# A change to a kernel

A Trainium2 kernel in raw Bass. Each change is traced through the code before it is run; then its result is given, and at the end why.

## The inputs

From the reference program:

~~~python
D_MODEL = 1024
BATCH = 1
SEQ = 1024
DEPTH = 1
CHUNK = 64
HEAD_DIM = 64
D_MIX = D_MODEL
DA = 3 * D_MIX // 8
DC = D_MIX // 4
DB = D_MIX - DA - DC
HA = DA // HEAD_DIM
HB = DB // HEAD_DIM
CONV_K = 4
LORA_W = 64
LORA_A = 64
LORA_G = 128
LORA_V = 32
RWKV_SIZES = (DB, DB, DB, LORA_W, LORA_A, LORA_G)
RWKV_COLS = sum(RWKV_SIZES)
S5_GC = 16
S5_G = DC // S5_GC
S5_P = 64
IN_SIZES = (DA, DA, DA, HA, HA, RWKV_COLS, DC)
IN_COLS = sum(IN_SIZES)
N_GROUPS = 4
EXPERTS_PER_GROUP = 8
N_EXPERTS = N_GROUPS * EXPERTS_PER_GROUP
TOP_K = 2
D_EXPERT = D_MODEL // 2
ROW_BLOCK = 128
NORM_EPS = 1e-6
HEAD_NORM_EPS = 1e-5
RWKV_GN_EPS = 64e-5
L2_EPS = 1e-12
IN_SPLITS = [int(s) for s in np.cumsum(IN_SIZES)[:-1]]
RWKV_SPLITS = [int(s) for s in np.cumsum(RWKV_SIZES)[:-1]]
kernel_name = 'hybrid_mlstm_rwkv7_s5_hmoe_adaln'
~~~

The reference program's inputs, by name, type and shape:

~~~text
x: float32 [1, 1024, 1024]
c: float32 [1, 1024]
ada_w: float32 [1, 1024, 6144]
ada_b: float32 [1, 6144]
norm_mix: float32 [1, 1024]
norm_ffn: float32 [1, 1024]
norm_final: float32 [1024]
w_in: float32 [1, 1024, 2828]
w_out: float32 [1, 1024, 1024]
mlstm_conv_w: float32 [1, 4, 384]
mlstm_conv_b: float32 [1, 384]
mlstm_w_q: float32 [1, 6, 64, 64]
mlstm_w_k: float32 [1, 6, 64, 64]
mlstm_b_i: float32 [1, 6]
mlstm_b_f: float32 [1, 6]
mlstm_norm_w: float32 [1, 384]
rwkv_mu: float32 [1, 1408]
rwkv_w0: float32 [1, 384]
rwkv_w_up: float32 [1, 64, 384]
rwkv_a0: float32 [1, 384]
rwkv_a_up: float32 [1, 64, 384]
rwkv_g_up: float32 [1, 128, 384]
rwkv_k_k: float32 [1, 384]
rwkv_k_a: float32 [1, 384]
rwkv_r_k: float32 [1, 6, 64]
rwkv_ln_w: float32 [1, 384]
rwkv_ln_b: float32 [1, 384]
rwkv_v0: float32 [0, 384]
rwkv_v_dn: float32 [0, 384, 32]
rwkv_v_up: float32 [0, 32, 384]
s5_a_re: float32 [1, 16, 64]
s5_a_im: float32 [1, 16, 64]
s5_log_dt: float32 [1, 16]
s5_b_re: float32 [1, 16, 64, 16]
s5_b_im: float32 [1, 16, 64, 16]
s5_c_re: float32 [1, 16, 16, 64]
s5_c_im: float32 [1, 16, 16, 64]
s5_d: float32 [1, 256]
s5_glu_w: float32 [1, 256, 256]
s5_glu_b: float32 [1, 256]
moe_w_rg: float32 [1, 1024, 4]
moe_b_rg: float32 [1, 4]
moe_w_re: float32 [1, 1024, 32]
moe_b_re: float32 [1, 32]
moe_w1: float32 [1, 32, 1024, 512]
moe_w3: float32 [1, 32, 1024, 512]
moe_w2: float32 [1, 32, 512, 1024]
~~~

## The kernel

This version passes the check below. Parts that the changes do not touch are left out, as marked.

~~~python
from contextlib import ExitStack, contextmanager
import numpy as np
import concourse.bass as bass
from concourse import mybir
F32 = mybir.dt.float32
I32 = mybir.dt.int32
ALU = mybir.AluOpType
ACT = mybir.ActivationFunctionType
AX = mybir.AxisListType
P = 128
D = 1024
S = 1024
KT = D // P
NT = S // P
# ... lines 15 to 25 left out
NG, EPG, NE = 4, 8, 32
DE = 512
UT = 32
UPB = (3, 2)
UPR = sum(UPB)
ROWS = UT * UPR
HALF_E = (NE - 2) // 2
MAX_EXTRA = 23
NV = 2 + HALF_E + MAX_EXTRA
NBLK = 2 * (HALF_E + MAX_EXTRA)
ROUTE_COLS = 2 * P + NG + NE + ROWS + NV + 2 * NT + (NE - 2) + NBLK + 1
# ... lines 37 to 42 stand in the diff
PB_AT = W13_STEP - 3 * (1 + S)
BIG = 1.0e30
NORM_EPS, HEAD_EPS, GN_EPS = 1e-6, 1e-5, 64e-5
RWKV_DECAY = -0.5 * float(np.exp(-0.5))
COLS = {}
# ... lines 48 to 55 left out
class Chain:
    def __init__(self, eng, sem):
        self.eng, self.sem, self.n = eng, sem, 0
    def add(self, ins):
        ins.then_inc(self.sem, 1)
        self.n += 1
    def sync(self):
        if self.n:
            self.eng.wait_ge(self.sem, self.n)
    def link(self, ins):
        self.add(ins)
        self.sync()
@contextmanager
def phase_semaphores(nc):
    taken = []
    def sem(name):
        taken.append(nc.alloc_semaphore(name))
        return taken[-1]
    yield sem
    nc.clear_and_free_semaphores(taken)
    nc.all_engine_barrier()
# ... lines 77 to 87 left out
def phase_norm1(nc, t, io):
    ps, hT = t["ps"], t["hT"]
    with ExitStack() as ctx:
        sb = lambda n, s, d=F32: ctx.enter_context(nc.sbuf_tensor(n, s, d))
        sem = ctx.enter_context(phase_semaphores(nc))
# ... lines 93 to 97 left out
        ss = sb("n1_ss", [P, NT])
# ... lines 99 to 102 left out
        sums_ready, var_ready, root_ready = sem("n1_sums"), sem("n1_var"), sem("n1_root")
        h_ready, tr_done, tr_taken = sem("n1_h_ready"), sem("n1_tr_done"), sem("n1_tr_taken")
        row_done, row_taken = sem("n1_row_done"), sem("n1_row_taken")
        mod_done, mod_ready, dve_c = sem("n1_mod_done"), sem("n1_mod_ready"), sem("n1_dve")
# ... lines 107 to 110 left out
        with nc.Block() as block:
            @block.sync
            def _(sp):
                sp.dma_start(t["cols"][:, :], io["cols"]).then_inc(const_in, 16)
                sp.dma_start(t["ident"][:, :], io["ident"]).then_inc(const_in, 16)
                for n in range(4):
                    sp.dma_start(xs[:, 2 * n:2 * n + 2, :], x[:, 2 * n:2 * n + 2, :]).then_inc(x_in[n], 16)
                for n in BY_HALF:
                    sp.dma_start(w[:, n, :, :], ada[:, :, n * 512:(n + 1) * 512]).then_inc(w_in[n], 16)
                for b in range(2):
                    load_w_in(sp, io, t, b)
            @block.gpsimd
            def _(pool):
                nc.gpsimd.memset(t["cond"][:, :, :], 0.0).then_inc(padded, 1)
                nc.gpsimd.memset(t["ones"][:, :], 1.0).then_inc(padded, 1)
            @block.scalar
            def _(act):
# ... lines 128 to 131 left out
                def take(i):
                    for half in range(2):
                        g = 2 * i + half
                        act.wait_ge(tr_done, g + 1)
                        A(hT[:, 4 * half:4 * half + 4, i * P:(i + 1) * P],
                          ps[4 + g % 4][:, :].rearrange("p (k n) -> p k n", k=4), ACT.Copy).then_inc(tr_taken, 1)
                for n in range(4):
                    act.wait_ge(x_in[n], 16)
                    for i in (2 * n, 2 * n + 1):
                        if i:
                            act.wait_ge(sums_ready, i)
                        A(junk[:, :], xs[:, i, :], ACT.Square, accum_out=ss[:, i:i + 1]).then_inc(sums_ready, 1)
                    act.wait_ge(var_ready, n + 1)
                    A(rstd[:, 2 * n:2 * n + 2], ss[:, 2 * n:2 * n + 2], ACT.Sqrt).then_inc(root_ready, 1)
# ... lines 146 to 156 left out
            def _(dve):
# ... lines 158 to 162 left out
                for n in range(4):
                    pair = slice(2 * n, 2 * n + 2)
                    dve.wait_ge(sums_ready, 2 * n + 2)
                    V.tensor_scalar(ss[:, pair], ss[:, pair], 1.0 / D, NORM_EPS, ALU.mult, ALU.add).then_inc(var_ready, 1)
# ... lines 167 to 217 left out
def phase_a(nc, t, io):
    ps = t["ps"]
    with ExitStack() as ctx:
        sb = lambda n, s, d=F32: ctx.enter_context(nc.sbuf_tensor(n, s, d))
        sem = ctx.enter_context(phase_semaphores(nc))
        ring = t["ring"]
# ... lines 224 to 252 left out
        x_ready, y_done, y_taken = sem("pa_x_ready"), sem("pa_y_done"), sem("pa_y_taken")
        yt_done, yt_taken, dve_c = sem("pa_yt_done"), sem("pa_yt_taken"), sem("pa_dve")
# ... lines 255 to 259 left out
        with nc.Block() as block:
            @block.sync
            def _(sp):
                sp.dma_start(braw[:, :, :, :], io["s5_bc"]).then_inc(small_in, 16)
                sp.dma_start(gluw[:, :, :], io["glu_w"].rearrange("o (k p) n -> p (o k) n", p=P)).then_inc(small_in, 16)
                sp.wait_ge(u_done, J5)
                load_w_in(sp, io, t, 2)
                sp.wait_ge(proj_done, 2 * tiles_to(1))
                load_w_in(sp, io, t, 3)
                sp.wait_ge(k_ready, 1)
                sp.wait_ge(pads, 3)
                for j in range(J5):
                    sp.dma_start(tz[j * GC:(j + 1) * GC, :, j * GC:], kt[:, :, 0:P - j * GC]).then_inc(tz_in, 16)
                for b in (4, 5):
                    sp.wait_ge(proj_done, 2 * tiles_to(b - 2))
                    load_w_in(sp, io, t, b)
            @block.gpsimd
            def _(pool):
                nc.gpsimd.memset(t["pB"][:, :, 0:1], 0.0).then_inc(pads, 1)
                nc.gpsimd.memset(xb[:, :, :, 0:1], 0.0).then_inc(pads, 1)
                nc.gpsimd.memset(tz[:, :, :], 0.0).then_inc(pads, 1)
            @block.scalar
            def _(act):
# ... lines 283 to 289 left out
                for j in range(J5):
                    act.wait_ge(u_done, j + 1)
                    A(um[:, :, j, :], ps[j % 2][:, 0:DC].rearrange("p (g c) -> p g c", g=G5), ACT.Copy).then_inc(u_taken, 1)
                for b in range(4):
                    act.wait_ge(us_done, b + 1)
                    A(us[:, 4 * b:4 * b + 4, :].rearrange("p g m -> p (g m)"), ps[2 + b][:, :], ACT.Copy).then_inc(us_taken, 1)
                for mt in range(len(tiles)):
                    for half in range(2):
                        g = 2 * mt + half
                        act.wait_ge(proj_done, g + 1)
                        A(t["pB"][:, mt, 1 + half * 512:1 + (half + 1) * 512], ps[g % 2][:, :], ACT.Copy).then_inc(proj_taken, 1)
# ... lines 301 to 338 left out
            def _(dve):
# ... lines 340 to 441 left out
                diag = tmp[0:GC, 0, 0:G5 * GC].rearrange("p (g c) -> p g c", g=G5)
# ... lines 443 to 476 left out
            def _(pe):
                mm, tr, ident = nc.tensor.matmul, nc.tensor.transpose, t["ident"][:, :]
# ... lines 479 to 564 left out
def phase_b(nc, t, io):
    ps = t["ps"]
    pB, at, bt, bonus, ec = t["pB"], t["a_til"], t["b_hat"], t["bonus"], t["chunk_decay"]
    with ExitStack() as ctx:
        sb = lambda n, s, d=F32: ctx.enter_context(nc.sbuf_tensor(n, s, d, side="right"))
        sem = ctx.enter_context(phase_semaphores(nc))
        ring = t["ring"]
# ... lines 572 to 582 left out
        kk_ready, sq_ready, ss_done, ss_taken, root = (sem("pb_kk"), sem("pb_sq"), sem("pb_ss_done"),
                                                       sem("pb_ss_taken"), sem("pb_root"))
        rk_ready, bon_done, bon_taken, q_free = sem("pb_rk"), sem("pb_bon_done"), sem("pb_bon_taken"), sem("pb_q_free")
        dve_c = sem("pb_dve")
# ... lines 587 to 589 left out
        with nc.Block() as block:
            @block.sync
            def _(sp):
                load_w_in(sp, io, t, 6)
                sp.dma_start(lora[:, :], io["lora"]).then_inc(small_in, 16)
                sp.dma_start(cst[:, :], io["rwkv_cst"]).then_inc(small_in, 16)
                sp.wait_ge(proj_done, n_cm)
                load_w_in(sp, io, t, 7)
            @block.gpsimd
            def _(pool):
                nc.gpsimd.memset(blank[:, :], 0.0).then_inc(blank_ready, 1)
                nc.gpsimd.memset(t["qk"][:, :, 0:CONV_K - 1], 0.0)
                nc.gpsimd.memset(t["seg64"][:, :], 1.0).then_inc(seg_ready, 1)
                pool.wait_ge(seg_ready, 1)
                nc.gpsimd.memset(t["seg64"][:, 0::HD], 0.0).then_inc(seg_ready, 1)
# ... lines 605 to 708 left out
            def _(pe):
# ... lines 710 to 741 left out
                def ss(q):
# ... lines 743 to 764 left out
def phase_c(nc, t, io):
    ps = t["ps"]
    pB, at, bt = t["pB"], t["a_til"], t["b_hat"]
    with ExitStack() as ctx:
        sb = lambda n, s, d=F32: ctx.enter_context(nc.sbuf_tensor(n, s, d, side="right"))
        sem = ctx.enter_context(phase_semaphores(nc))
# ... lines 771 to 805 left out
        var_ready, root = sem("pc_var"), sem("pc_root")
        o_ready, ot_done, ot_taken = sem("pc_o_ready"), sem("pc_ot_done"), sem("pc_ot_taken")
        ada_in, ada_used, mod_taken = [sem("pc_ada_in0"), sem("pc_ada_in1")], sem("pc_ada_used"), sem("pc_mod_taken")
        row_ready, cols_done = sem("pc_ada_row_ready"), sem("pc_ada_cols")
        dve_c, pool_c = sem("pc_dve"), sem("pc_pool")
# ... lines 811 to 816 left out
        sum_bank = lambda h: ps[h]
# ... lines 818 to 826 left out
        with nc.Block() as block:
            @block.sync
            def _(sp):
                sp.dma_start(msk[:, :], io["rwkv_masks"]).then_inc(small_in, 16)
                sp.dma_start(rows[:, :, :], io["rows_rwkv"].rearrange("p (a n) -> p a n", a=2)).then_inc(small_in, 16)
                sp.dma_start(gup[:, :], io["g_up"]).then_inc(small_in, 16)
                weights = io["ada_w"].rearrange("o (k p) n -> p (o k) n", p=P)
                for b in range(NB):
                    if b >= 2:
                        sp.wait_ge(ada_used, b - 1)
                    c0 = 2 * D + b * 256
                    sp.dma_start(ada[:, b % 2, :, :], weights[:, :, c0:c0 + 256]).then_inc(ada_in[b % 2], 16)
                sp.dma_start(t["pd_cst"][:, :], io["mlstm_cst"]).then_inc(t["pd_small_in"], 16)
                sp.dma_start(t["pd_wqk"][:, :, :, :], io["wqk"]).then_inc(t["pd_small_in"], 16)
                sp.dma_start(t["pd_nw"][:, :], io["rows_mlstm"]).then_inc(t["pd_small_in"], 16)
            @block.gpsimd
            def _(pool):
                nc.gpsimd.memset(st[:, :, :], 0.0).then_inc(zeroed, 1)
                ch = Chain(pool, pool_c)
                G = nc.gpsimd
                qk = t["qk"]
                for q in range(QA):
                    for b in reversed(range(S // CB)):
                        x = lambda j: qk[:, q, b * CB + j:b * CB + j + CB]
                        cw = lambda j: col(t, "conv_w", q * CONV_K + j)
                        ch.link(G.tensor_scalar(cv[:, 0, :], x(0), cw(0), col(t, "conv_b", q), ALU.mult, ALU.add))
                        for j in range(1, CONV_K):
                            ch.link(G.tensor_scalar(cv[:, 1, :], x(j), cw(j), None, ALU.mult))
                            o_ = x(CONV_K - 1) if j == CONV_K - 1 else cv[:, 0, :]
                            ch.link(G.tensor_tensor(o_, cv[:, 0, :], cv[:, 1, :], ALU.add))
# ... lines 857 to 981 left out
                def add(i, s, h):
                    hs = slice(3 * h, 3 * h + 3)
                    if s == 1:
                        dve.wait_ge(x_init, i + 1)
                    else:
                        dve.wait_ge(added[h], NAD * i + AD[s])
                    dve.wait_ge(st_done[h], NST * i + s + 1)
                    V.tensor_tensor(X[:, i % 2, hs, :], X[:, i % 2, hs, :], heads3(sum_bank(h)), ALU.add
                                    ).then_inc(added[h], 1)
# ... lines 991 to 1023 left out
                    ch.add(V.tensor_copy(id2[chunk_rows[c], :], t["ident"][chunk_rows[c], chunk_rows[c]]))
# ... lines 1025 to 1073 left out
            def _(pe):
                mm, tr = nc.tensor.matmul, nc.tensor.transpose
# ... lines 1076 to 1270 left out
def phase_d(nc, t, io):
    ps = t["ps"]
# ... lines 1273 to 1278 left out
    with ExitStack() as ctx:
        sb = lambda n, s, d=F32: ctx.enter_context(nc.sbuf_tensor(n, s, d, side="right"))
        sem = ctx.enter_context(phase_semaphores(nc))
# ... lines 1282 to 1313 left out
        var_ready, root, y_late = sem("pd_var"), sem("pd_root"), sem("pd_y_late")
        o_ready, mean_ready, dev_ready, sq_ready, factor_ready = (sem("pd_o"), sem("pd_mean"), sem("pd_dev"), sem("pd_sq"),
                                                                  sem("pd_factor"))
        dve_c, pool_c = sem("pd_dve"), sem("pd_pool")
# ... lines 1318 to 1331 left out
        LAST_PARTS = range(LOOP_PARTS[-1][-1] + 1, 2 * NT)
# ... lines 1333 to 1340 left out
        with nc.Block() as block:
            @block.sync
            def _(sp):
                sp.dma_start(w_part, io["w_out"].rearrange("o (k p) n -> p (o k) n", p=P)[:, 6:KT, :]).then_inc(parts_at, 16)
                sp.wait_ge(mod_row, 1)
                sp.dma_start(io["mod_rows"], mrow[:, :]).then_inc(mod_out, 16)
                sp.wait_ge(mod_out, 16)
                row_of = lambda lo, hi: io["mod_rows"][lo:hi, :].rearrange("(o r) n -> o (r n)", o=1)
                for a in range(3):
                    sp.dma_start(t["mod2"][:, a, :], row_of(a * KT, a * KT + KT).broadcast_to([P, D])).then_inc(mod_in, 16)
                for g in range(4):
                    sp.dma_start(t["gate2"][UT * g:UT * g + UT, :],
                                 row_of(3 * KT + 2 * g, 3 * KT + 2 * g + 2).broadcast_to([UT, D // 4])).then_inc(mod_in, 16)
                sp.wait_ge(m_ready, 1)
                sp.dma_start(m_rows, M[:, :]).then_inc(m_out, 16)
                sp.wait_ge(m_out, 16)
                for i in range(NT):
                    src = m_rows[i * HA:(i + 1) * HA, :].rearrange("(o h) n -> o (h n)", o=1).broadcast_to([P, HA * P])
                    if i >= 4:
                        sp.wait_ge(e_ready, HA * (i - 3))
                    sp.dma_start(Mb[:, i % 4, :, :].rearrange("p h n -> p (h n)"), src).then_inc(mb_in[i], 16)
                sp.dma_start(t["wout_lo"][:, :, :], io["w_out"].rearrange("o (k p) n -> p (o k) n", p=P)[:, 0:3, :]
                             ).then_inc(t["wout_lo_in"], 16)
                sp.wait_ge(mod_in, 112)
# ... lines 1365 to 1405 left out
            def _(act):
# ... lines 1407 to 1468 left out
                late = list(LAST_PARTS)
# ... lines 1470 to 1474 left out
            def _(dve):
# ... lines 1476 to 1533 left out
                def variance(g):
                    m = mom[:, 2, tiles(g), :]
                    ch.sync()
                    V.tensor_scalar(m, m, 4.0 * HEAD_EPS, None, ALU.add).then_inc(var_ready, 1)
                def factor(g):
                    n = tiles(g)
                    dve.wait_ge(root, g + 1)
                    ch.link(V.reciprocal(mom[:, 3, n, :], mom[:, 2, n, :]))
                    V.tensor_tensor(mom[:, 3, n, :], mom[:, 3, n, :], mom[:, 0, n, :], ALU.mult).then_inc(factor_ready, 1)
                def output(i):
# ... lines 1544 to 1548 left out
                    dve.wait_ge(o_ready, 1)
# ... lines 1550 to 1592 left out
                V.scalar_tensor_tensor(ov, ov, 1.0, nw[:, :].unsqueeze(1).broadcast_to([P, NT, DA]), ALU.add, ALU.mult
                                       ).then_inc(o_ready, 1)
# ... lines 1595 to 1619 left out
            def _(pe):
                mm, tr = nc.tensor.matmul, nc.tensor.transpose
                ident = t["ident"]
# ... lines 1623 to 1695 left out
                tr(ps[7][0:4 * KT, 0:P], t["mod_cols"][:, :], ident[:, :]).then_inc(mod_turned, 1)
# ... lines 1697 to 1709 left out
                mm(ps[1][0:G, P:P + NT], pair_rows, mp[:, 0:NT], start=True, stop=True).then_inc(mp_done, 1)
# ... lines 1711 to 1739 left out
                late = list(LAST_PARTS)
# ... lines 1741 to 1763 left out
def load_w2(eng, io, t, u, expert):
    eng.dma_start(w2_slot(t, u), io["moe_w2"][bass.ds(expert, 1), :, :].rearrange("e p n -> (e p) n")).then_inc(t["w2_in"][u], 16)
def gather_rows(pool, io, t, u, lo, n, index, landed):
    pool.indirect_dma_start(out=t["xg"][lo:lo + n, u, :], out_offset=None, in_=io["h2"],
                            in_offset=bass.IndirectOffsetOnAxis(ap=index, axis=0), bounds_check=S - 1, oob_is_err=False
                            ).then_inc(landed, 16)
def phase_e(nc, t, io):
    ps = t["ps"]
    mod, x1 = t["mod2"], t["x1"]
    with ExitStack() as ctx:
        sb = lambda n, s, d=F32: ctx.enter_context(nc.sbuf_tensor(n, s, d, side="right"))
        sem = ctx.enter_context(phase_semaphores(nc))
        wr = sb("pe_wr", [P, KT, NG + NE])
        br = sb("pe_br", [P, NG + NE])
        diag = sb("pe_diag", [P, 2, 512])
# ... lines 1779 to 1784 left out
        ss = sb("pe_ss", [P, 3, NT])
        lg = sb("pe_lg", [P, NT, NG + NE])
        R = sb("pe_R", [P, 8, NT])
        g4 = sb("pe_g4", [P, 3, NT, NG])
        e32 = sb("pe_e32", [P, 6, NT, NE])
        place = sb("pe_place", [P, 3, 2 * NT])
        cum = sb("pe_cum", [P, NT + 1, NE])
        cb = sb("pe_cb", [P, 9, NE])
# ... lines 1793 to 1798 stand in the diff
        early_ready, early_done, early_tab = sem("pe_early_ready"), sem("pe_early_done"), sem("pe_early_tab")
        early = sb("pe_early", [P, 2, NT])
        held_ready, row_of_blocks = sem("pe_held_ready"), sem("pe_row_of_blocks")
        mix_done, x1_ready, mix_taken = sem("pe_mix_done"), sem("pe_x1_ready"), sem("pe_mix_taken")
        sq, var_ready, root, h2_ready = sem("pe_sq"), sem("pe_var"), sem("pe_root"), sem("pe_h2_ready")
# ... lines 1804 to 1806 left out
        cum_ready, rank_done, dve_c = sem("pe_cum"), sem("pe_rank"), sem("pe_dve")
# ... lines 1808 to 1820 left out
        with nc.Block() as block:
# ... lines 1822 to 1846 left out
            def _(pool):
                ch = Chain(pool, pool_c)
                nc.gpsimd.memset(t["xg"][:, :, :], 0.0).then_inc(rows_blank, 1)
                for i in range(NT):
                    ch.link(nc.gpsimd.tensor_tensor(x1[:, i, :], x1[:, i, :], mod[:, 0, :], ALU.mult))
                    pool.wait_ge(x_in[i], 16)
                    nc.gpsimd.tensor_tensor(x1[:, i, :], x1[:, i, :], xr[:, i % 3, :], ALU.add).then_inc(u_ready, 1)
                pool.wait_ge(early_tab, 1)
                pool.wait_ge(rows_blank, 1)
                for u in range(2):
                    pool.wait_ge(h2_out[u], 16 * (NT // 2))
                for u in range(2):
                    gather_rows(nc.gpsimd, io, t, u, 0, UT * UPB[0], t["tab"][0:UT * UPB[0], 0, u:u + 1], t["x_in"][u])
            @block.scalar
            def _(act):
                A = nc.scalar.activation
                for i in range(NT + 2):
                    if 1 <= i <= NT:
                        act.wait_ge(var_ready, i)
                        A(ss[:, 1, i - 1:i], ss[:, 1, i - 1:i], ACT.Sqrt).then_inc(root, 1)
                    if i < NT:
                        act.wait_ge(x1_ready, i + 1)
                        if i:
                            act.wait_ge(sq, i)
                        A(tmp[:, 1, :], x1[:, i, :], ACT.Square, accum_out=ss[:, 0, i:i + 1]).then_inc(sq, 1)
                    if i >= 2:
                        for g in range(2):
                            act.wait_ge(t_done, 2 * (i - 2) + g + 1)
                            if i >= 4:
                                act.wait_ge(lg_done, i - 3)
                            A(hT[:, (i - 2) % 2, 4 * g:4 * g + 4, :], ps[4 + g][:, :].rearrange("p (k n) -> p k n", k=4),
                              ACT.Copy).then_inc(t_taken, 1)
                act.wait_ge(x_ready, 1)
                A(g4[:, 1, :, :], g4[:, 1, :, :], ACT.Exp).then_inc(x_done, 1)
                A(R[:, 5, :], R[:, 5, :], ACT.Exp).then_inc(x_done, 1)
            @block.vector
            def _(dve):
# ... lines 1884 to 1931 left out
                def variance(i):
                    dve.wait_ge(sq, i + 1)
                    V.tensor_scalar(ss[:, 1, i:i + 1], ss[:, 0, i:i + 1], 1.0 / D, NORM_EPS, ALU.mult, ALU.add
                                    ).then_inc(var_ready, 1)
                def normed(i):
                    dve.wait_ge(root, i + 1)
# ... lines 1938 to 1950 left out
                for i in range(NT):
# ... lines 1952 to 1956 left out
                    dve.sem_inc(x1_ready, 1)
# ... lines 1958 to 1970 left out
                dve.sem_inc(cum_ready, 1)
                dve.sem_inc(x_ready, 1)
                dve.wait_ge(rank_done, 1)
                cnt = ps[1][:, 0:NE]
                many, rank, room, start, more, extra, extra_end, shift, turn_ = (cb[:, k, :] for k in range(9))
# ... lines 1976 to 1992 left out
                V.tensor_scalar(t["tab"][:, 0, 0:2], ps[4][0:UT * UPB[0], 0:2], float(S), None, ALU.add).then_inc(early_tab, 1)
# ... lines 1994 to 2017 left out
                pos, round_, slot = (place[:, k, :] for k in range(3))
# ... lines 2019 to 2025 left out
                for k in range(2):
                    V.tensor_tensor(hot_slot[k], slot_no.unsqueeze(1).broadcast_to([P, NT, ROWS]),
                                    slot[:, k * NT:k * NT + NT].unsqueeze(2).broadcast_to([P, NT, ROWS]), ALU.is_equal
                                    ).then_inc(hot_ready, 1)
# ... lines 2030 to 2033 left out
                                               ALU.add, ALU.mult))
                ch.add(V.tensor_reduce(held_by[ranked, :], match[ranked, rest], AX.X, ALU.add))
# ... lines 2036 to 2046 stand in the diff
                                           ALU.add))
                V.tensor_scalar(t["tab"][0:UT, 2, :], ps[7][0:UT, 0:NV], float(S), None, ALU.add).then_inc(tab_ready, 1)
# ... lines 2049 to 2052 left out
                ch.link(V.reciprocal(R[:, 1, :], R[:, 1, :]))
# ... lines 2054 to 2058 left out
            def _(pe):
# ... lines 2060 to 2096 left out
                        nc.tensor.matmul(ps[3][:, :], t["ident"][:, :], cst[:, 0:512], start=True, stop=True)
# ... lines 2098 to 2130 left out
                for a in range(2 * NT):
                    k, i = divmod(a, NT)
                    if i == 0:
                        pe.wait_ge(hot_ready, k + 1)
                    for bank, n in ((2, slice(UT, ROWS)), (7, slice(0, UT))):
                        last = nc.tensor.matmul(ps[bank][0:n.stop - n.start, 0:NV], hot_slot[k][:, i, n], hot_round[:, a, :],
# ... lines 2137 to 2139 left out
                nc.tensor.matmul(ps[3][0:1, 0:NBLK], held_by[:, :], to_blocks, start=True, stop=True).then_inc(row_of_blocks, 1)
def phase_moe(nc, t, io):
    ps = t["ps"]
# ... lines 2143 to 2148 stand in the diff
        t["third"] = sb("mo_third", [P, W13 + KF * D])
        token_id = sb("mo_token", [UT * UPB[1], 3], I32)
        xT = sb("mo_xT", [P, 2, KT, UT * UPB[0]])
        th = sb("mo_th", [P, UPB[0], P])
        hh = sb("mo_hh", [P, UPB[0], P])
        hhT = sb("mo_hhT", [P, UPB[0], KF, UT])
        yb = sb("mo_y", [UT * UPB[0], 2, D])
# ... lines 2156 to 2162 stand in the diff
        s_done, y_taken, dve_c = sem("mo_s_done"), sem("mo_y_taken"), sem("mo_dve")
        ident, blk, xg = t["ident"], t["blk"], t["xg"]
# ... lines 2165 to 2175 stand in the diff
                self.w, self.w_loads, self.low, self.x_at = w, w_loads, low, x_at
            def h(self, i):
                return ps[h_banks[self.u][i]][:, 0:2 * P].rearrange("p (c n) -> p c n", c=2)
        def first_blocks():
            return [Block(u, u, UPB[0], UPB[0] * u, UPB[0] * u, UPR * u, 1, u, 1, 0, 0) for u in range(2)]
        def round_blocks(r):
            third = isinstance(r, int) and r == 0
            return [Block(2 * r + 2 + u, u, UPB[u], FIRST + UPR * r + UPB[0] * u, UPB[0] * u,
# ... lines 2184 to 2187 left out
        with nc.Block() as block:
            @block.sync
            def _(sp):
                def expert(r, u):
                    return sp.value_load(blk[0:1, bass.ds(2 * r + u, 1)], min_val=0, max_val=NE - 1)
                def first_weights(r, u, freed_by, through):
# ... lines 2194 to 2197 left out
                    sp.wait_ge(f_done, through)
# ... lines 2199 to 2209 left out
                first_weights(1, 0, 1, FIRST)
                second_weights(0, 1, UPB[0])
                second_weights(1, 0, FIRST)
                first_weights(1, 1, 3, FIRST + UPR)
                with sp.Fori(0, n - 1) as r0:
                    r = r0 + 1
                    first_weights(r + 1, 0, 2 * r + 2, FIRST + UPR * r + UPB[0])
                    second_weights(r, 1, FIRST + UPR * r)
# ... lines 2218 to 2230 stand in the diff
                    rows = UT * UPB[1]
                    pool.wait_ge(t_done, 2 * (2 * r + u) + 2)
                    if u == 0:
                        nc.gpsimd.tensor_copy(token_id[0:UT, 2:3], t["tab"][0:UT, 2, bass.ds(r + 2, 1)]).then_inc(token_ready, 1)
                    nc.gpsimd.tensor_copy(token_id[0:rows, u:u + 1], t["tab"][0:rows, u, bass.ds(r + 2, 1)]).then_inc(token_ready, 1)
                    pool.wait_ge(token_ready, 3 * r + u + 2)
                    pool.sem_inc(held, 1)
# ... lines 2238 to 2240 left out
                def store(x):
                    for i in range(x.units):
                        pool.wait_ge(y_taken, x.n + i + 1)
                        pool.sem_inc(held, 1)
# ... lines 2245 to 2262 left out
                with pool.Fori(0, n) as r:
                    round_(r + 1, round_blocks(r))
                round_(n + 1, round_blocks(n), more=1)
# ... lines 2266 to 2278 stand in the diff
                    act.wait_ge(t_done, 2 * x.b + g + 1)
                    A(xT[:, x.u, 4 * g:4 * g + 4, 0:n], x_bank[:, 0:4 * n].rearrange("p (k n) -> p k n", k=4),
                      ACT.Copy).then_inc(t_taken, 1)
                def step(x, p=None, nxt=None):
# ... lines 2283 to 2287 left out
                    for i in range(x.units):
                        act.wait_ge(f_done, x.n + i + 1)
# ... lines 2290 to 2299 left out
                step(x[1], x[0], nxt=round_blocks(0)[0])
                round_(0, x)
                with act.Fori(0, n - 1) as r:
# ... lines 2303 to 2308 stand in the diff
                def swiglu(x, i):
                    dst, h = hh[:, i, :], x.h(i)
                    dve.wait_ge(tanh_done, x.n + i + 1)
                    V.scalar_tensor_tensor(dst, th[:, i, :], 1.0, h[:, 0, :], ALU.add, ALU.mult).then_inc(dve_c, 1)
                    dve.wait_ge(dve_c, x.n + i + 1)
                    V.tensor_tensor(dst, dst, h[:, 1, :], ALU.mult).then_inc(hh_ready, 1)
                def result(x, i, first=False, last=None):
# ... lines 2316 to 2318 left out
                    bank = y_bank if last is None else end_banks[last % 2]
# ... lines 2320 to 2323 left out
                    last_op.then_inc(y_taken, 1)
# ... lines 2325 to 2340 left out
                step(x[1], x[0], first=True)
                round_(0, x, first=True)
# ... lines 2343 to 2351 stand in the diff
                def tokens(x, g):
                    if g == 0:
# ... lines 2354 to 2358 left out
                    pe.sem_inc(x_held, 1)
                    rows = UT * UPB[0]
                    for k in range(4):
                        last = tr(x_bank[:, k * rows:(k + 1) * rows], xg[0:rows, x.u, 4 * g + k::KT], ident[0:rows, 0:rows])
                    last.then_inc(t_done, 1)
                def products(x, i, c):
                    for k in range(KPC * c, KPC * c + KPC):
                        for j in range(KF):
                            last = mm(x.h(i)[32 * j:32 * j + 32, :, :], xT[:, x.u, k, x.x_at + UT * i:x.x_at + UT * i + UT],
                                      w13[x.w][:, k, :, j * P:(j + 1) * P], start=(k == 0), stop=(k == KT - 1))
                    return last
# ... lines 2370 to 2376 stand in the diff
                    if last:
                        pe.wait_ge(y_taken, x.n + i - 1)
                    elif i or not isinstance(x.n, int) or x.n:
                        pe.wait_ge(y_taken, x.n + i)
# ... lines 2381 to 2388 left out
                def step(x, p=None, nxt=None, free=None, end=False):
                    pe.wait_ge(t_taken, 2 * x.b + 2)
                    for c in range(CHUNKS):
                        pe.wait_ge(w13_in[x.w][c], 16 * x.w_loads)
                        for i in range(x.units):
# ... lines 2394 to 2396 left out
                            if c == CHUNKS - 1:
                                last.then_inc(f_done, 1)
# ... lines 2399 to 2421 left out
                step(x[1], x[0], round_blocks(0)[0], free=UPB[0])
                round_(0, x, free=FIRST)
                with pe.Fori(0, n - 1) as r:
                    round_(r + 1, round_blocks(r))
                round_(n, round_blocks(n - 1), more=False)
                b = round_blocks(n)[1]
# ... lines 2428 to 2500 stand in the diff
    io["h2"] = nc.dram_tensor("h2_rows", (S, D), F32, kind="Internal").ap()
    io["y_rows"] = nc.dram_tensor("y_rows", (NV * ROWS, D), F32, kind="Internal").ap()
    with ExitStack() as ctx:
        def put(stack, name, shape, dtype=F32, side="left"):
            t[name] = stack.enter_context(nc.sbuf_tensor(name, shape, dtype, side=side))
        t = {"psum": ctx.enter_context(nc.psum_tensor("bank", [P, 8, 512], F32))}
        t["ps"] = [t["psum"][:, i, :] for i in range(8)]
        put(ctx, "ident", [P, P])
        with ExitStack() as late, ExitStack() as mix:
# ... lines 2510 to 2515 left out
            sem = shared.enter_context(phase_semaphores(nc))
# ... lines 2517 to 2520 left out
            with ExitStack() as heads:
                with ExitStack() as norm, phase_semaphores(nc) as sem:
# ... lines 2523 to 2541 left out
                with phase_semaphores(nc) as sem:
                    t["pd_small_in"] = sem("pd_small_in")
                    phase_c(nc, t, io)
                    put(late, "x1", [P, NT, D], side="right")
                    put(late, "gate2", [P, D // 4], side="right")
# ... lines 2547 to 2553 stand in the diff
            put(late, "wout", [P, KT, D], side="right")
            phase_e(nc, t, io)
# ... lines 2556 to 2562 stand in the diff
    tile_cols = lambda v: v.reshape(-1, P).T
    cols = np.zeros((P, NCOLS), f)
    def put(name, v):
        lo, hi = COLS[name]
        cols[:v.shape[0], lo:hi] = v
# ... lines 2568 to 2633 left out
    for lo, hi, v in zip(ends[:-1], ends[1:], (np.arange(ROWS), np.arange(NV), np.concatenate([token, token], axis=1),
                                               np.arange(NE - 2), to_blocks, place_no)):
# ... lines 2636 to 2657 left out
    arrays, io = {}, {}
# ... lines 2659 to 2661 left out
        io[name] = nc.dram_tensor(f"in_{name}", a.shape, mybir.dt.from_np(a.dtype), kind="ExternalInput").ap()
# ... lines 2663 to 2666 left out
~~~

## The check

Each version is built for the chip and then run in the instruction-level simulator with its race detector on. The run must end, and the outputs must be finite and agree with the reference within bounds. A version can fail by a data race, a semaphore race, a deadlock, NaN or inf, wrong values, a read of memory that it has not written, or a refusal by the build. The simulator fills memory that was never written with NaN and refuses most reads of bytes that still belong to an earlier tile.

## Change 1, to the kernel above

~~~diff
--- before.py
+++ after.py
@@ -37,6 +37,7 @@
 MLSTM_COLS = HA + NT * HA + NT + 2 + (QA + 1) * P
 CHUNKS, KPC = 4, KT // 4
 ROUND = 1.5 * 2 ** 23
+FAR = 2 ** 20
 W13 = 2 * KT * DE
 W13_STEP = W13 + 16
 QK_AT = 2 * S
@@ -1793,6 +1794,7 @@
         match = sb("pe_match", [P, NE])
         held_by = sb("pe_held_by", [P // 2, 1])
         bf = sb("pe_bf", [1, 4])
+        late_from = sb("pe_late_from", [P, 1])
         wout_in, x_in = [sem(f"pe_wout{k}") for k in range(6)], [sem(f"pe_x_in{i}") for i in range(NT)]
         small_in, cst_in = sem("pe_small_in"), sem("pe_cst_in")
         hot_ready, tab_done, tab_ready = sem("pe_hot_ready"), sem("pe_tab_done"), sem("pe_tab_ready")
@@ -2036,11 +2038,17 @@
                 ch.link(V.tensor_scalar(match[late_, :], extra_end[late_, :], place_no[late_, :], None, ALU.is_le))
                 ch.link(V.tensor_reduce(held_by[late_, :], match[late_, :], AX.X, ALU.add))
                 V.tensor_scalar(held_by[late_, :], held_by[late_, :], float(NE - 1), None, ALU.min).then_inc(held_ready, 1)
+                dve.wait_ge(hot_ready, 2)
                 for k in range(4):
                     ch.add(V.tensor_scalar(bf[:, k:k + 1], extra_end[0:1, NE - 1:NE], float(HALF_E - k), None, ALU.add))
                 ch.sync()
                 ch.add(V.tensor_copy(t["blk"][:, NBLK:NBLK + 4], bf[:, :]))
-                ch.add(V.tensor_copy(t["pos"][:, :], pos))
+                ch.link(V.tensor_scalar(late_from[:, :], extra_end[:, NE - 1:NE], float(ROWS), float((HALF_E + 1) * ROWS),
+                                        ALU.mult, ALU.add))
+                ch.link(V.tensor_scalar(slot, pos, late_from[:, :], float(FAR), ALU.is_ge, ALU.mult))
+                ch.add(V.tensor_tensor(t["pos"][:, 0, :], pos, slot, ALU.add))
+                ch.link(V.tensor_scalar(slot, slot, -1.0, float(FAR), ALU.mult, ALU.add))
+                ch.add(V.tensor_tensor(t["pos"][:, 1, :], pos, slot, ALU.add))
                 dve.wait_ge(tab_done, 1)
                 for u in range(2):
                     ch.add(V.tensor_scalar(t["tab"][0:2 * UT, u, 2:], ps[2][2 * UT * u:2 * UT * u + 2 * UT, 2:NV], float(S), None,
@@ -2143,6 +2151,7 @@
     KF = DE // P
     DQ = D // 4
     FIRST = 2 * UPB[0]
+    W2_FREE = (W13 + KF * D) // D
     with ExitStack() as ctx:
         sb = lambda n, s, d=F32: ctx.enter_context(nc.sbuf_tensor(n, s, d))
         sem = ctx.enter_context(phase_semaphores(nc))
@@ -2156,7 +2165,6 @@
         y_out = [sem(f"mo_y_out{i}") for i in range(FIRST)]
         end_out = sem("mo_end_out")
         token_ready, held, x_held = sem("mo_token"), sem("mo_held"), sem("mo_x_held")
-        all_written = sem("mo_all_written")
         t_done, t_taken = sem("mo_t_done"), sem("mo_t_taken")
         c_done, f_done, tanh_done, hh_ready = sem("mo_c_done"), sem("mo_f_done"), sem("mo_tanh"), sem("mo_hh")
         hT_done, hT_taken = sem("mo_hT_done"), sem("mo_hT_taken")
@@ -2165,11 +2173,25 @@
         w13_in, w2_in, x_in, x_low = t["w13_in"], t["w2_in"], t["x_in"], t["x_low"]
         w13 = [w13_slot(t, u).rearrange("p (k c n) -> p k c n", k=KT, c=2) for u in range(3)]
         w2 = [w2_slot(t, u).rearrange("p (k n) -> p k n", k=KF) for u in range(3)]
-        x_bank = ps[0]
+        x_bank, t_bank = ps[6], ps[0]
         h_banks = ((1, 2, 3), (4, 5, 3))
         y_bank = ps[7][:, 0:DQ]
         end_banks = (y_bank, x_bank[:, 0:DQ])
         y_rows = io["y_rows"].rearrange("(w s) n -> w s n", s=UT)
+        x1, wts, pos = t["x1"], t["wts"], t["pos"]
+        freed = lambda lo, n: t["big"][:, lo:lo + n]
+        nf, sq_out = freed(4 * D, D), freed(5 * D, D)
+        diag = freed(6 * D, 8 * P).rearrange("p (i k n) -> p i k n", i=NT // 2, k=2)
+        y_of = lambda a: t["third"][:, a * D:(a + 1) * D] if a < W2_FREE else freed((a - W2_FREE) * D, D)
+        ss = sb("mo_ss", [P, 3, NT])
+        sum_banks = (2, 4, 0, 6)
+        sum_bank = lambda i: t["psum"][:, sum_banks[i // 2]:sum_banks[i // 2] + 2, :].rearrange("p b n -> p (b n)")
+        nf_in, y_in = sem("mo_nf_in"), [sem(f"mo_y_in{i}") for i in range(NT)]
+        diag_ready, summed = sem("mo_diag"), sem("mo_summed")
+        x2_ready, sq, var_ready, root, o_ready, out_done = (sem("mo_x2"), sem("mo_sqs"), sem("mo_var"), sem("mo_root"),
+                                                            sem("mo_o"), sem("mo_out"))
+        out_c = sem("mo_out_dve")
+        out = io["out"].rearrange("b (i p) d -> p (b i) d", p=P)
         class Block:
             def __init__(self, b, u, units, n, y, row, loads, w, w_loads, low, x_at):
                 self.b, self.u, self.units, self.n, self.y, self.row, self.loads = b, u, units, n, y, row, loads
@@ -2218,13 +2240,18 @@
                     first_weights(r + 1, 1, 2 * r + 3, FIRST + UPR * r + UPR)
                     second_weights(r + 1, 0, FIRST + UPR * r + UPB[0])
                 second_weights(n, 1, FIRST + UPR * n)
+                sp.wait_ge(f_done, FIRST + UPR * n + UPB[0])
+                sp.dma_start(nf, io["rows_norm"]).then_inc(nf_in, 16)
                 for x in round_blocks(n):
                     for i in range(x.units):
                         sp.wait_ge(y_taken, x.n + i + 1)
                         sp.sem_inc(held, 1)
                         sp.dma_start(y_rows[bass.ds(x.row + i, 1), :, :].rearrange("w s n -> (w s) n"), yb[UT * i:UT * i + UT, x.u, :]
                                      ).then_inc(end_out, 16)
-                sp.wait_ge(end_out, 16 * UPR)
+                for i in range(NT):
+                    sp.wait_ge(o_ready, i + 1)
+                    sp.dma_start(out[:, i, :], x1[:, i, :]).then_inc(out_done, 16)
+                sp.wait_ge(out_done, 16 * NT)
             @block.gpsimd
             def _(pool):
                 def gather(r, u):
@@ -2266,13 +2293,27 @@
                 round_(n + 2, round_blocks(n + 1), more=0)
                 for i in range(FIRST):
                     pool.wait_ge(y_out[i], 16 * n + 48 if i < UPR else 16)
-                pool.sem_inc(all_written, 1)
+                def rows_of(i, k, late):
+                    a = k * NT + i
+                    nc.gpsimd.indirect_dma_start(
+                        out=y_of(2 * i + k), out_offset=None, in_=io["y_rows"],
+                        in_offset=bass.IndirectOffsetOnAxis(ap=pos[:, late, a:a + 1], axis=0),
+                        bounds_check=NV * ROWS - 1, oob_is_err=False).then_inc(y_in[i], 16)
+                for i in range(NT):
+                    if 2 * i == W2_FREE:
+                        pool.wait_ge(f_done, FIRST + UPR * (n + 2) + UPB[0])
+                    for k in range(2):
+                        rows_of(i, k, 0)
+                pool.wait_ge(end_out, 16 * UPR)
+                for i in range(NT):
+                    for k in range(2):
+                        rows_of(i, k, 1)
             @block.scalar
             def _(act):
                 A = nc.scalar.activation
                 def turned(x):
                     act.wait_ge(hT_done, x.b + 1)
-                    A(hhT[:, 0:x.units, :, :].rearrange("p i j s -> p (i j s)"), ps[6][:, 0:x.units * P], ACT.Copy
+                    A(hhT[:, 0:x.units, :, :].rearrange("p i j s -> p (i j s)"), t_bank[:, 0:x.units * P], ACT.Copy
                       ).then_inc(hT_taken, 1)
                 def tokens(x, g):
                     n = UT * UPB[0]
@@ -2303,6 +2344,16 @@
                     round_(r + 1, round_blocks(r))
                 round_(n, round_blocks(n - 1), more=False)
                 turned(round_blocks(n)[1])
+                for i in range(NT):
+                    if i % 2:
+                        act.wait_ge(summed, i // 2 + 1)
+                    else:
+                        act.wait_ge(x2_ready, i // 2 + 1)
+                    if i:
+                        act.wait_ge(sq, i)
+                    A(sq_out, sum_bank(i) if i % 2 else x1[:, i, :], ACT.Square, accum_out=ss[:, 0, i:i + 1]).then_inc(sq, 1)
+                    act.wait_ge(var_ready, i + 1)
+                    A(ss[:, 1, i:i + 1], ss[:, 1, i:i + 1], ACT.Sqrt).then_inc(root, 1)
             @block.vector
             def _(dve):
                 V = nc.vector
@@ -2343,9 +2394,41 @@
                 with dve.Fori(0, n - 1) as r:
                     round_(r + 1, round_blocks(r))
                 round_(n, round_blocks(n - 1), end=True)
+                dve.wait_ge(f_done, FIRST + UPR * n + UPB[0])
+                for i in range(NT // 2):
+                    for k in range(2):
+                        V.tensor_scalar(diag[:, i, k, :], ident[:, :], wts[:, k, 2 * i + 1:2 * i + 2], None, ALU.mult
+                                        ).then_inc(diag_ready, 1)
                 b = round_blocks(n)[1]
                 for i in range(b.units):
                     result(b, i, last=UPB[0] + i)
+                ch = Chain(dve, out_c)
+                def gathered(i):
+                    dve.wait_ge(y_in[i], 64)
+                    ch.link(V.scalar_tensor_tensor(x1[:, i, :], y_of(2 * i), wts[:, 0, i:i + 1], x1[:, i, :], ALU.mult, ALU.add))
+                    V.scalar_tensor_tensor(x1[:, i, :], y_of(2 * i + 1), wts[:, 1, i:i + 1], x1[:, i, :], ALU.mult, ALU.add
+                                           ).then_inc(x2_ready, 1)
+                def variance(i):
+                    dve.wait_ge(sq, i + 1)
+                    V.tensor_scalar(ss[:, 1, i:i + 1], ss[:, 0, i:i + 1], 1.0 / D, NORM_EPS, ALU.mult, ALU.add
+                                    ).then_inc(var_ready, 1)
+                def finish(i):
+                    dve.wait_ge(root, i + 1)
+                    ch.link(V.reciprocal(ss[:, 2, i:i + 1], ss[:, 1, i:i + 1]))
+                    V.scalar_tensor_tensor(x1[:, i, :], sum_bank(i) if i % 2 else x1[:, i, :], ss[:, 2, i:i + 1], nf,
+                                           ALU.mult, ALU.mult).then_inc(o_ready, 1)
+                gathered(0)
+                dve.wait_ge(nf_in, 16)
+                for i in range(2, NT, 2):
+                    variance(i - 2)
+                    gathered(i)
+                    finish(i - 2)
+                    variance(i - 1)
+                    finish(i - 1)
+                variance(NT - 2)
+                finish(NT - 2)
+                variance(NT - 1)
+                finish(NT - 1)
             @block.tensor
             def _(pe):
                 mm, tr = nc.tensor.matmul, nc.tensor.transpose
@@ -2370,7 +2453,7 @@
                 def turn(x):
                     for i in range(x.units):
                         pe.wait_ge(hh_ready, x.n + i + 1)
-                        last = tr(ps[6][:, i * P:(i + 1) * P], hh[:, i, :], ident[:, :])
+                        last = tr(t_bank[:, i * P:(i + 1) * P], hh[:, i, :], ident[:, :])
                     last.then_inc(hT_done, 1)
                 def second(x, i, last=None):
                     bank = y_bank if last is None else end_banks[last % 2]
@@ -2428,73 +2511,20 @@
                 turn(b)
                 for i in range(b.units):
                     second(b, i, UPB[0] + i)
-def phase_out(nc, t, io):
-    x1 = t["x1"]
-    with ExitStack() as ctx:
-        sb = lambda n, s, d=F32: ctx.enter_context(nc.sbuf_tensor(n, s, d))
-        sem = ctx.enter_context(phase_semaphores(nc))
-        nf = sb("po_nf", [P, D])
-        yg = sb("po_y", [P, NT, 2, D])
-        sq_out = sb("po_sq", [P, D])
-        ss = sb("po_ss", [P, 3, NT])
-        nf_in, y_in = sem("po_nf_in"), [sem(f"po_y_in{i}") for i in range(NT)]
-        x2_ready, sq, var_ready, root, o_ready, out_done = (sem("po_x2"), sem("po_sqs"), sem("po_var"), sem("po_root"),
-                                                            sem("po_o"), sem("po_out"))
-        dve_c = sem("po_dve")
-        out = io["out"].rearrange("b (i p) d -> p (b i) d", p=P)
-        with nc.Block() as block:
-            @block.sync
-            def _(sp):
-                sp.dma_start(nf[:, :], io["rows_norm"]).then_inc(nf_in, 16)
-                for i in range(NT):
-                    sp.wait_ge(o_ready, i + 1)
-                    sp.dma_start(out[:, i, :], x1[:, i, :]).then_inc(out_done, 16)
-                sp.wait_ge(out_done, 16 * NT)
-            @block.gpsimd
-            def _(pool):
-                for i in range(NT):
-                    for k in range(2):
-                        a = k * NT + i
-                        nc.gpsimd.indirect_dma_start(
-                            out=yg[:, i, k, :], out_offset=None, in_=io["y_rows"],
-                            in_offset=bass.IndirectOffsetOnAxis(ap=t["pos"][:, a:a + 1], axis=0)).then_inc(y_in[i], 16)
-            @block.scalar
-            def _(act):
-                for i in range(NT):
-                    act.wait_ge(x2_ready, i + 1)
-                    if i:
-                        act.wait_ge(sq, i)
-                    nc.scalar.activation(sq_out[:, :], x1[:, i, :], ACT.Square, accum_out=ss[:, 0, i:i + 1]).then_inc(sq, 1)
-                    act.wait_ge(var_ready, i + 1)
-                    nc.scalar.activation(ss[:, 1, i:i + 1], ss[:, 1, i:i + 1], ACT.Sqrt).then_inc(root, 1)
-            @block.vector
-            def _(dve):
-                ch = Chain(dve, dve_c)
-                V = nc.vector
-                def variance(i):
-                    dve.wait_ge(sq, i + 1)
-                    V.tensor_scalar(ss[:, 1, i:i + 1], ss[:, 0, i:i + 1], 1.0 / D, NORM_EPS, ALU.mult, ALU.add
-                                    ).then_inc(var_ready, 1)
-                def finish(i):
-                    dve.wait_ge(root, i + 1)
-                    ch.link(V.reciprocal(ss[:, 2, i:i + 1], ss[:, 1, i:i + 1]))
-                    V.scalar_tensor_tensor(x1[:, i, :], x1[:, i, :], ss[:, 2, i:i + 1], nf[:, :], ALU.mult, ALU.mult
-                                           ).then_inc(o_ready, 1)
-                for i in range(NT):
-                    dve.wait_ge(y_in[i], 32)
-                    if i == 0:
-                        dve.wait_ge(nf_in, 16)
-                    a, b = yg[:, i, 0, :], yg[:, i, 1, :]
-                    ch.link(V.scalar_tensor_tensor(x1[:, i, :], a, t["wts"][:, 0, i:i + 1], x1[:, i, :], ALU.mult, ALU.add))
-                    V.scalar_tensor_tensor(x1[:, i, :], b, t["wts"][:, 1, i:i + 1], x1[:, i, :], ALU.mult, ALU.add
-                                           ).then_inc(x2_ready, 1)
-                    if i:
-                        variance(i - 1)
-                    if i >= 2:
-                        finish(i - 2)
-                finish(NT - 2)
-                variance(NT - 1)
-                finish(NT - 1)
+                def add(i, lhs, rhs, start=False, stop=False):
+                    bank = sum_banks[i // 2]
+                    for hf in range(2):
+                        last = mm(ps[bank + hf], lhs, rhs[:, hf * 512:hf * 512 + 512], start=start, stop=stop)
+                    return last
+                for i in range(1, NT, 2):
+                    if i == NT - 1:
+                        pe.wait_ge(y_taken, FIRST + UPR * (n + 1))
+                    add(i, ident[:, :], x1[:, i, :], start=True)
+                pe.wait_ge(diag_ready, NT)
+                for i in range(1, NT, 2):
+                    pe.wait_ge(y_in[i], 64)
+                    add(i, diag[:, i // 2, 0, :], y_of(2 * i))
+                    add(i, diag[:, i // 2, 1, :], y_of(2 * i + 1), stop=True).then_inc(summed, 1)
 def build_program(nc, io):
     io["mod_rows"] = nc.dram_tensor("mod_rows", (4 * KT, P), F32, kind="Internal").ap()
     io["m_rows"] = nc.dram_tensor("m_rows", (NT * HA, P), F32, kind="Internal").ap()
@@ -2547,7 +2577,7 @@
                     t["mod2"] = t["pB"][:, 8:11, 0:D]
                     phase_d(nc, t, io)
             put(late, "wts", [P, 2, NT], side="right")
-            put(late, "pos", [P, 2 * NT], I32, side="right")
+            put(late, "pos", [P, 2, 2 * NT], I32, side="right")
             put(late, "blk", [1, NBLK + 4], I32, side="right")
             put(late, "tab", [UT * UPB[0], 3, NV], I32, side="right")
             put(late, "xg", [UT * UPB[0], 2, D], side="right")
@@ -2556,7 +2586,6 @@
             phase_moe(nc, t, io)
             shared.close()
             mix.close()
-            phase_out(nc, t, io)
 def host_layout(inp):
     f = np.float32
     a = {k: np.asarray(v) for k, v in inp.items()}
~~~

### Trace

1. Hunks in the diff's order.
 - Constants: `FAR = 2 ** 20`.
 - phase_e: `late_from` [P,1], a wait on `hot_ready`, `slot` reused as scratch, and `t["pos"]` written as two index tables.
 - phase_moe setup: `all_written` removed; `W2_FREE`; `x_bank` and `t_bank` swapped between ps[6] and ps[0]; views into `big` and `third`; `sum_bank`; new semaphores.
 - sync: the `nf` load and the `out` stores; its `end_out` wait goes.
 - gpsimd: two gather passes and an `end_out` wait.
 - scalar and vector: norm of the output. tensor: `add` into the sum banks.
 - `phase_out` removed; `pos` becomes [P,2,16].

2. Index arithmetic. ROWS = 32·5 = 160, HALF_E = 15, NV = 40. `late_from` is (extra + 16)·160. The bf values give rounds counted as 15 + extra, so the last round is n = 14 + extra. A round's tab column is `bass.ds(r + 2, 1)`, so its rows begin at (n+2)·160 = (extra+16)·160. The threshold matches the first row of the last round. For a late row, slot = FAR: table 0 holds pos + FAR and table 1 holds pos. For an early row, slot = 0: table 0 holds pos, and `slot * -1 + FAR` puts pos + FAR in table 1. All values are below 2^24, so fp32 is exact. `bounds_check=NV * ROWS - 1` is 6399, so FAR indices are dropped with `oob_is_err=False`. Each token row is fetched by exactly one pass.

3. Is the reuse of `slot` ordered? Its readers in the printed lines are the two `hot_slot` compares, and `dve.wait_ge(hot_ready, 2)` waits for both. `late_from` and the first `slot` write are links. The read `ch.add(... t["pos"][:, 0, :], pos, slot ...)` is followed without a wait by `ch.link(V.tensor_scalar(slot, slot, ...))`, a write after a read on one engine. The Trainium skill's vector page says the next DVE op does not start until the pipe empties (except between unheld neighbours) and warns about stale read-after-write; here the earlier op reads, at the same offsets, ahead of a later op streaming the same columns. A wrong value is not produced in stream order. A detector that treats such pairs strictly remains a small risk. The last add reads `slot` after the link's wait.

4. Do the reused SBUF views overlap? W13 = 8192, KF·D = 4096, W2_FREE = 12. `y_of(0..11)` fills `third` exactly (12288 columns). `y_of(12..15)` uses big 0 to 4D. `nf` is 4D to 5D, `sq_out` 5D to 6D, `diag` 6D to 7D (4·2·128 = 1024). The end is 7168, inside W13 = 8192 of slot 1. No overlap, provided slot 1 starts at 0 of `big`; `w13_slot` is left out.

5. When are those bytes free? The block (n,0) ends at f_done = 6 + 5n + 3. sync waits `FIRST + UPR * n + UPB[0]`, and so does vector before `diag`. gpsimd's n is two smaller, as shown by `round_(n + 2, round_blocks(n + 1), more=0)` being its last round; its wait `FIRST + UPR * (n + 2) + UPB[0]` is the same number, met at i = 6 where 2i = 12. `third` serves only round 0 by `third = isinstance(r, int) and r == 0`; gpsimd has waited for later `y_out` stores first. `sq_out` is first written after x2_ready, which follows vector's f_done wait.

6. Are y_rows reads safe? `y_out[i]` reaches 16·n' + 48 for five slots, that is the first blocks plus rounds up to n'+1. Round n is stored by sync on `end_out`, 16·UPR. Pass 0 runs while those stores may be in flight, but its live indices lie below `late_from`, so real bytes are disjoint. Pass 1 waits `end_out`. Pass 0 and pass 1 also write the same `y_of` tiles without a wait between. The skill's DMA page states that two DMAs are not ordered, so could they collide? A token partition has an in-range index in only one pass, so real bytes are disjoint again. A detector that takes the static pattern would report both pairs; one that takes actual rows would not. Nothing printed decides this.

7. Counts on `y_in[i]`: four gathers of 16 each, wait 64, so the full sum is the only value met. Even i is awaited by vector, odd i by tensor. A stale row from pass 0 is filled before any read.

8. PSUM. The swap is consistent: tokens use `x_bank`, both `turn` and `turned` use `t_bank`, and `end_banks` follows x_bank. Sum banks are pairs (2,3), (4,5), (0,1), (6,7). After `turn(b)`, every `hh_ready` has been awaited, so the h banks 1 to 5 have been read. Bank 0 is read by `turned` under hT_taken; the wait in `second` is left out. Banks 6 and 7 are used at i = 7 after `y_taken >= FIRST + UPR * (n + 1)`, all results. Each `add` half is 512 columns, one bank. Each bank has its own start, so interleaving between the ident and diag products clears nobody else's bits. Reading two banks in one scalar or vector instruction is allowed by the advanced-details page of the Trainium skill.

9. Tensor reads `x1` at odd i; vector's `gathered` writes even i only. `finish` for odd i overwrites x1 after root, after sq, after `summed`, which fires on the last matmul of that i, and matmuls complete in program order. `diag_ready` is 4·2 = 8 = NT.

10. Deadlock run. vector finishes its last results, sync stores, `end_out` reaches 80, gpsimd issues pass 1, `gathered(0)` proceeds. scalar i=0 needs x2_ready 1; vector then does variance(0), gathered(2), finish(0), variance(1). scalar i=1 needs summed 1, which tensor supplies without vector. i=2 needs x2_ready 2, already given by gathered(2). The last trip, i=6, does variance(4), gathered(6), finish(4), variance(5), finish(5), then 6 and 7 follow. No cycle.

11. Operands. `finish` reads one tensor from PSUM and `nf` from SBUF, a legal pair. `diag` scales ident by a [P,1] column. Removed waits: sync's `end_out` is taken over by gpsimd, and `all_written` has no printed waiter. `rows_norm`, `wts` and `x1` keep their names. Space growth is small: 96 bytes for `ss`, 64 for `pos`, 4 before padding for `late_from`.

12. Weighing. No certain fault appears. The riskiest new access is the pair of gather passes beside the last stores; `slot`'s selection against `late_from` closes it in real bytes, and `pool.wait_ge(end_out, 16 * UPR)` closes the late rows. The remaining doubt is a race report on statically overlapping gathers, ahead of the `slot` rewrite. The forecast is a pass.

Verdict before the run: it passes the check (chance of passing: 66 in 100).

### Result

The version failed with a data race.

~~~text
RaceCondition: Single-core race (core 0)
WRITE(mo_third) without proper synchronization with prior op WRITE(mo_third) that updates mo_y_in0 to 16, but this WRITE only waited on mo_y_in0 >= 0 since its last clear or decrement (167 increments before that are not counted). Both are SDMA packets (numbered per (queue, engine) ring, over the whole run, in the order their producers registered them): prior is packets on SWDGE queue 0 (qPoolDynamic) engines 0,1,2,3,4,5,6,7,8,9,10,11,12,13,14,15 (#123 on engine 0); current is packets on SWDGE queue 0 (qPoolDynamic) engines 0,1,2,3,4,5,6,7,8,9,10,11,12,13,14,15 (#139 on engine 0): same ring (en [cut]
Prior Instruction I-9987 :  PL DMACopy out=[dt.float32@mo_third_set:[[12288, 128], [1, 1024]]] in=[dt.float32@y_rows_set:[[1024, 6400], [1, 1024]], dt.int32@pos_set:[[32, 128], [1, 1]], R[Pool_val_6399_9985]] queue=qPoolDynamic mode=Copy oob_is_err=False cce_op=AluOpType.bypass single_packet=False ant_dge_precooked=False  update:S[mo_y_in0]+=16
Current Instruction I-10041 :  PL DMACopy out=[dt.float32@mo_third_set:[[12288, 128], [1, 1024]]] in=[dt.float32@y_rows_set:[[1024, 6400], [1, 1024]], dt.int32@pos_set+16:[[32, 128], [1, 1]], R[Pool_val_6399_10039]] queue=qPoolDynamic mode=Copy oob_is_err=False cce_op=AluOpType.bypass single_packet=False ant_dge_precooked=False  update:S[mo_y_in0]+=16
~~~

## Trying a fix

Step 6 named this pair: prior I-9987 (`pos_set`) and current I-10041 (`pos_set+16`) are `rows_of(0, 0, 0)` and `rows_of(0, 0, 1)`, both writing `mo_third`. Pool waited only `mo_y_in0 >= 0`; the ring text is cut. Pass 1 must await both pass-0 gathers, 32, for every `i`.

~~~diff
--- before.py
+++ after.py
@@ -2307,4 +2307,5 @@
                 pool.wait_ge(end_out, 16 * UPR)
                 for i in range(NT):
+                    pool.wait_ge(y_in[i], 32)
                     for k in range(2):
                         rows_of(i, k, 1)
~~~

Before pass 1 only two gathers raise each `y_in[i]`, so 32 proves that both landed, in `third` and `big` alike. Pass 1 then raises the count to the 64 that vector and tensor await, so no cycle forms and no space is added. Pass 0's reads of `y_rows` beside the last stores could still be reported, but those stores finished before the reported write without a message. The untested tail of norms and sums is the main remaining risk. Chance of passing: 85 in 100.

The patched version passed the check.

The run confirms that the wait on `y_in[i]` orders the two passes, for the tiles in `third` and in `big`, and that the tail of norms and sums holds; the patched version was not run on a chip. The patch cures the reported race and keeps both passes. It gives up the overlap of a tile's late gathers with its own first gathers.

## Why change 1 failed

On one SDMA engine, queue order puts a later packet's write after an earlier packet's read, not after its write; the Trainium skill's DMA page leaves that order to the completion semaphore. The removed `phase_out` wrote each `yg[:, i, k, :]` once, so no such pair existed. The real bytes are disjoint if a dropped index writes nothing, which the patched version needs too; on that footing only the checker objects.

The trace in hindsight. Step 6 reached the exact pair and then let it go. It wrote that passes 0 and 1 "write the same `y_of` tiles without a wait between", and ended with "Nothing printed decides this". It left open that the checker might judge by the rows that the indices select. The check is for unordered accesses; both gathers declare the whole tile as `out`, and the DMA rule that the step cites gives two writes no order. That made a race report the likelier forecast before the run.

Step 7 checked that 64 is a safe final count, but not that any wait separates the first 32 from the last 32.

Step 6's other suspicion, pass 0 reading `y_rows` beside sync's last stores, and step 3's `slot` rewrite both stand unchanged in the patched version, and the simulator reported neither there. Step 6 tied the two pairs together, "would report both pairs", which the two runs together contradict: the failing run reported the writes to `y_of`, and the passing run did not report the `y_rows` reads. Step 12 weighed the certain unordered write as a remaining doubt.

To carry over. When a change gathers into one SBUF tile in two masked passes, look for a wait on the first pass's completion semaphore before the second is issued; rows disjoint by index value and a shared queue do not supply that order to the checker.
